# A change to a kernel

A Trainium2 kernel in raw Bass. Each change is traced through the code before it is run; then its result is given, and at the end why.

## The inputs

From the reference program:

~~~python
D_MODEL = 2048
BATCH = 1
SEQ = 256
DEPTH = 1
N_HEADS = 16
HEAD_DIM = 128
D_ATTN = N_HEADS * HEAD_DIM
MOBA_BLOCK = 256
MOBA_TOPK = 3
Q_CHUNK = 16
ROPE_THETA = 500000.0
ROT_DIM = HEAD_DIM // 4
D_RNN = 2048
N_RNN_BLOCKS = 16
RNN_BLOCK = D_RNN // N_RNN_BLOCKS
CONV_WIDTH = 4
LRU_C = 8.0
MEM_LEN = 256
MEM_HEADS = 4
MEM_HEAD_DIM = 128
D_MEM = MEM_HEADS * MEM_HEAD_DIM
D_FF = -(-8 * D_MODEL // (3 * 256)) * 256
IN_WIDTH = 2 * D_RNN + 3 * D_ATTN + 2 * D_MODEL
RMS_EPS = 1e-6
NEG_INF = -1e30
kernel_name = "hawk_moba_gated_hybrid"
_drawn_inputs = setup_inputs
def setup_inputs(seed: int = 0) -> dict:
    key = jax.random.key(seed)
    ks = jax.random.split(key, 32)
    f32 = jnp.float32
    def nrm(k, shape, fan_in):
        return jax.random.normal(k, shape, f32) * (fan_in ** -0.5)
    def gain(k, shape):
        return 1.0 + 0.02 * jax.random.normal(k, shape, f32)
    def bias(k, shape):
        return 0.01 * jax.random.normal(k, shape, f32)
    L = DEPTH
    x = jax.random.normal(ks[0], (BATCH, SEQ, D_MODEL), f32)
    mem = jax.random.normal(ks[1], (BATCH, MEM_LEN, D_MODEL), f32)
    offset = jax.random.randint(ks[2], (BATCH, 1), 0, 1024, dtype=jnp.int32)
    positions = (offset + jnp.arange(SEQ, dtype=jnp.int32)[None, :]).astype(jnp.int32)
    a_init = jax.random.uniform(ks[3], (L, D_RNN), f32, 0.9, 0.999)
    lru_lambda = jnp.log(a_init) - jnp.log1p(-a_init)
    return {
        "x": x,
        "mem": mem,
        "positions": positions,
        "norm_mix_g": gain(ks[4], (L, D_MODEL)),
        "w_in": nrm(ks[5], (L, D_MODEL, IN_WIDTH), D_MODEL),
        "conv_w": nrm(ks[6], (L, CONV_WIDTH, D_RNN), CONV_WIDTH),
        "conv_b": bias(ks[7], (L, D_RNN)),
        "lru_w_a": nrm(ks[8], (L, N_RNN_BLOCKS, RNN_BLOCK, RNN_BLOCK), RNN_BLOCK),
        "lru_b_a": bias(ks[9], (L, D_RNN)),
        "lru_w_i": nrm(ks[10], (L, N_RNN_BLOCKS, RNN_BLOCK, RNN_BLOCK), RNN_BLOCK),
        "lru_b_i": bias(ks[11], (L, D_RNN)),
        "lru_lambda": lru_lambda,
        "w_rnn_proj": nrm(ks[12], (L, D_RNN, D_MODEL), D_RNN),
        "w_attn_proj": nrm(ks[13], (L, D_ATTN, D_MODEL), D_ATTN),
        "w_mix_out": nrm(ks[14], (L, D_MODEL, D_MODEL), D_MODEL),
        "norm_xq_g": gain(ks[15], (L, D_MODEL)),
        "norm_mem_g": gain(ks[16], (L, D_MODEL)),
        "w_xq": nrm(ks[17], (L, D_MODEL, D_MEM), D_MODEL),
        "w_xkv": nrm(ks[18], (L, D_MODEL, 2 * D_MEM), D_MODEL),
        "w_xo": nrm(ks[19], (L, D_MEM, D_MODEL), D_MEM),
        "norm_ffn_g": gain(ks[20], (L, D_MODEL)),
        "w_ffn_gate": nrm(ks[21], (L, D_MODEL, D_FF), D_MODEL),
        "w_ffn_up": nrm(ks[22], (L, D_MODEL, D_FF), D_MODEL),
        "w_ffn_down": nrm(ks[23], (L, D_FF, D_MODEL), D_FF),
        "norm_final_g": gain(ks[24], (D_MODEL,)),
    }
def setup_inputs(seed=0):
    import zlib
    import numpy as np
    out = dict(_drawn_inputs(seed))
    spreads = {}
    factors = {'norm_mix_g': 7.397,
     'conv_b': 7.219,
     'lru_b_a': 8.0,
     'lru_b_i': 8.0,
     'norm_xq_g': 8.0,
     'norm_mem_g': 8.0,
     'norm_ffn_g': 16.387,
     'norm_final_g': 8.076}
    for name, (base, spread) in spreads.items():
        noise = np.random.default_rng([zlib.crc32(name.encode()), seed]).standard_normal(out[name].shape)
        drawn = base * np.exp(spread * noise) if base else spread * noise
        out[name] = __import__('jax').numpy.asarray(drawn.astype(out[name].dtype))
    for name, factor in factors.items():
        out[name] = (out[name] * factor).astype(out[name].dtype)
    return out
~~~

## The kernel

This version passes the check below. Parts that the changes do not touch are left out, as marked.

~~~python
import numpy as np
import concourse.bass as bass
from concourse import mybir
from contextlib import ExitStack
F32 = mybir.dt.float32
F32R = mybir.dt.float32r
I32 = mybir.dt.int32
ALU = mybir.AluOpType
ACT = mybir.ActivationFunctionType
AX = mybir.AxisListType.X
P = 128
SEQ, D, F, MEM = 256, 2048, 5632, 256
TT = SEQ // P
GW = 512
KG = D // GW
NB = GW // P
KT = D // P
# ... lines 18 to 21 left out
CK = 2
CG = KT // CK
# ... lines 24 to 27 left out
ROT = 16
IN_COLS = {"xr": 0, "yr": D, "q": 2 * D, "k": 3 * D, "v": 4 * D, "g_rnn": 5 * D, "g_attn": 6 * D}
# ... lines 30 to 35 left out
for _j in range(KG):
# ... lines 37 to 39 left out
GROUPS += [("q", 0, KT), ("v", 0, KT), ("g_attn", 0, KT)]
for _j in range(1, KG):
    GROUPS += [("k", _j, KT), ("q", _j, KT), ("v", _j, KT), ("g_attn", _j, KT)]
GROUPS += [("attn_out", _j, KT) for _j in range(KG)]
GROUPS += [("mix", _j, KT) for _j in range(KG)]
GROUPS += [("mem_k", 0, KT), ("mem_q", 0, KT), ("mem_v", 0, KT)]
GROUPS += [("cross_out", _j, NB) for _j in range(KG)]
# ... lines 47 to 53 stand in the diff
             ("b", 0): "O0 O1 O3 W2 O5 W4 O7 W6 O8 O9".split(),
             ("b", 2): "O0 O1 W2 O3 W4 O5 T6+7+8+9".split()}
R_SUMS = [int(_step[1:]) for _step in RNN_PLANS[0] if _step[0] == "W"]
K_SUMS = [int(_step[1:]) for _step in KEY_PLAN if _step[0] == "W"]
A_SUMS = [int(_step[1:]) for _step in ATTN_PLAN if _step[0] == "W"]
X_SUMS = [int(_step[1:]) for _step in UP_PLAN if _step[0] == "W"]
F_SUMS = {_part: sorted({int(_step[1:]) for (_of, _j), _plan in DOWN_PLAN.items() if _of == _part for _step in _plan if _step[0] == "W"})
          for _part in ("a", "b")}
N0, GI, END, KIND, STEPS = {}, {}, {}, {}, {}
def steps_of(plan):
    steps = []
    for step in plan:
        if step[0] == "T":
            kps = [int(kp) for kp in step[1:].split("+")]
            steps += [("O", kp, half) for half in range(2) for kp in kps]
            continue
        kp = int(step[1:])
        steps += [("O", kp, 0), ("O", kp, 1)] if step[0] == "O" else [("A", kp, 0), ("B", kp, 1), ("C", kp, None), ("D", kp, None)]
    return steps
PLACED = []
for _stage, _j, _tiles in GROUPS:
# ... lines 75 to 80 stand in the diff
            PLACED.append(((_stage, _j), (_stage, _j + 1), ATTN_PLAN))
    elif _stage != "rnn_out":
        PLACED.append(((_stage, _j), None, _tiles // CK))
    elif _j % 2 == 0:
        PLACED.append(((_stage, _j), (_stage, _j + 1), RNN_PLANS[_j]))
for _part, _groups in (("a", FA), ("b", FB)):
    for _j in range(_groups):
        PLACED.append((("gate_" + _part, _j), ("up_" + _part, _j), FIRST_UP_PLAN if (_part, _j) == ("a", 0) else UP_PLAN))
    for _j in range(0, KG, 2):
# ... lines 90 to 93 left out
        N0[_first], GI[_first], END[_first] = _n, _g, _n + _plan
        _n, _g = _n + _plan, _g + 1
        continue
    STEPS[_first] = steps_of(_plan)
    for _c, (_kind, _kp, _half) in enumerate(STEPS[_first]):
        KIND[_n + _c] = _kind
    N0[_first], GI[_first], GI[_second] = _n, _g, _g + 1
    _n, _g = _n + len(STEPS[_first]), _g + 2
    END[_first], END[_second] = [N0[_first] + max(_c for _c, _step in enumerate(STEPS[_first]) if _step[0] == "O" and _step[2] == _half) + 1 for _half in range(2)]
# ... lines 103 to 109 left out
FIRST_SUM = {_first: next((_kp for _kind, _kp, _ in _steps if _kind == "A"), None) for _first, _steps in STEPS.items()}
def last_sum(first):
    kinds = [kind for kind, _, _ in STEPS[first]]
    return len(kinds) - 1 - kinds[::-1].index("D") if "D" in kinds else None
MEM_AT = [(1, 5), (2, 4), (2, 6), (3, 5)]
LAST_HALVES = [slice(D - GW, D - GW // 2), slice(D - GW // 2, D)]
OUT_PARTS = [slice(0, GW), slice(GW, D - GW), slice(D - GW, D)]
CW, CB, BA, BI, LAM = 0, 4, 5, 6, 7
def build(nc, dram):
    ctx = ExitStack()
    with ctx:
        sems = {}
        def sem(name):
            if name not in sems:
                sems[name] = ctx.enter_context(nc.semaphore(name))
            return sems[name]
        K1 = 1024
        total = 207 * K1 + 16 * K1 - SCRATCH
        ctx.enter_context(nc.sbuf_tensor("arena", [P, total], mybir.dt.uint8))
# ... lines 129 to 142 left out
        XH, XL = region(16 * K1), region(16 * K1)
        xhi, xlo = at("x_hi", XH, [KT, SEQ], F32R), at("x_lo", XL, [KT, SEQ], F32R)
        attn_fold = at("attn_tok", XH, [2, TT, GW])
# ... lines 146 to 148 left out
        U, V, G, S = region(32 * K1), region(32 * K1), region(16 * K1), region(16 * K1)
        vhi, vlo = at("v_hi", V, [KT, SEQ], F32R), at("v_lo", V + 16 * K1, [KT, SEQ], F32R)
# ... lines 151 to 164 left out
        kq_fold = at("kq_tok", U, [2, TT, GW])
        ktok, qtok = kq_fold[:, 0], kq_fold[:, 1]
        vtok = at("v_tok", U + 8 * K1, [TT, GW])
        kT = at("k_T", U + 12 * K1, [NB, SEQ])
        qT = at("q_T", U + 16 * K1, [NB, SEQ])
        prob = at("prob", U + 20 * K1, [NB, 3 * P])
        probT = at("prob_T", U + 26 * K1, [NB, 3 * P])
# ... lines 172 to 174 left out
        sig_attn = at("sig_attn", S, [TT, D])
# ... lines 176 to 178 left out
        fold = at("fold", S, [2, TT, GW])
# ... lines 180 to 183 left out
        STAGE = [region(4 * K1), region(4 * K1)]
        ks_hi = at("x_sums_hi", STAGE[0], [2, 4, P], F32R)
        xs_lo = at("x2_sums_lo", STAGE[1], [2, 4, P], F32R)
# ... lines 187 to 199 left out
        ident, mask, inv_freq = consts[:, 0:P], consts[:, P:3 * P], consts[:, 3 * P:3 * P + ROT]
# ... lines 201 to 217 left out
        rstd = {n: new("rstd_" + n, [TT]) for n in ss}
        hrstd = {n: new("hrstd_" + n, [TT]) for n in ss}
# ... lines 220 to 224 left out
        gps = [ctx.enter_context(nc.psum_tensor(f"group{p}", [P, TT, GW], F32)) for p in range(2)]
        side = [ctx.enter_context(nc.psum_tensor(f"side{p}", [P, NB, SEQ], F32)) for p in range(2)]
        P7, P6, P1, Q5 = [side[i // 2][:, 2 * (i % 2):2 * (i % 2) + 2, :].rearrange("p a b -> p (a b)") for i in range(4)]
# ... lines 228 to 230 left out
        w_used = [sem(f"w_used{s}") for s in range(R)]
        taken = [sem(f"taken{p}") for p in range(2)]
# ... lines 233 to 240 stand in the diff
            return g % 2, g // 2
        def wait_product(engine, end):
            s, used = slot_of(end - 1)
            engine.wait_ge(w_used[s], START + used + 1)
        def wait_taken(engine, g):
            p, before = buf_of(g)
            engine.wait_ge(taken[p], START + before + 1)
        block = ctx.enter_context(nc.Block())
        @block.sync
        def _(sync):
# ... lines 251 to 259 left out
            def pair(first, ws, row0, cols):
                for c, (_, kp, half) in enumerate(STEPS[first]):
                    if half is not None:
                        load(N0[first] + c, ws[half], row0 + kp * CK * P, cols[half])
            def x_pair(c):
                sync.dma_start(xT_in[:, c * CK:(c + 1) * CK, :], dram["x_T"][:, c * CK:(c + 1) * CK, :]).then_inc(sem(f"xT_loaded{c}"), 16)
            w_in = dram["w_in"]
            def in_group(name, j):
                group(N0[name, j], w_in, IN_COLS[name] + j * GW)
            for k, signal in enumerate((sem("first_loaded"), raw_full[0])):
                sync.dma_start(raw[:, 0, k], w_in[k * P:(k + 1) * P, IN_COLS["g_rnn"]:IN_COLS["g_rnn"] + GW]).then_inc(signal, 16)
# ... lines 271 to 275 left out
            for j in range(KG):
# ... lines 277 to 285 left out
                in_group("yr", j)
            in_group("k", 0)
            for q in range(0, KG, 2):
                pair(("rnn_out", q), (dram["w_rnn_proj"],) * 2, 0, (q * GW, (q + 1) * GW))
            for j in range(KG):
                if j == 0:
# ... lines 292 to 299 stand in the diff
                group(N0["mix", j], dram["w_mix_out"], j * GW)
            group(N0["mem_k", 0], dram["w_xkv"], 0)
# ... lines 302 to 310 left out
            for tt in range(TT):
                for done, cols in (("out_first", OUT_PARTS[0]), ("out_last", OUT_PARTS[2])):
                    sync.wait_ge(sem(done), tt + 1)
                    sync.dma_start(dram["out"][tt * P:(tt + 1) * P, cols], xres[:, tt, cols]).then_inc(sem("out_stored"), 16)
            sync.wait_ge(sem("out_stored"), 16 * TT * len(OUT_PARTS))
        @block.gpsimd
        def _(pool):
# ... lines 318 to 321 left out
            chain = [0]
            def then(inst):
                chain[0] += 1
                inst.then_inc(sem("pool_chain"), 1)
                pool.wait_ge(sem("pool_chain"), chain[0])
            def root_of(name):
                pool.wait_ge(sem("var_" + name), 1)
                G_.tensor_tensor(rstd[name][:, :], var[name][:, :], pw[:, :], ALU.pow).then_inc(sem("rstd_" + name), 1)
# ... lines 330 to 354 left out
            pool.wait_ge(sem("folded"), KG // 2)
# ... lines 356 to 365 left out
            for j in range(KG):
                cols = slice(j * GW, (j + 1) * GW)
# ... lines 368 to 374 left out
            pool.wait_ge(sem("folded"), sum(last_sum(first) is not None for first in STEPS if N0[first] < N0["down_b", 0]))
# ... lines 376 to 380 left out
        def _(pe):
# ... lines 382 to 387 left out
            def gemm_of(stage, j, xh, xl, tiles=KT, last=None):
                p, before = buf_of(GI[stage, j])
                for c in range(tiles // CK if last is None else last):
                    yield c
                    if c == 0:
                        pe.wait_ge(taken[p], START + before)
                    s, used = slot_of(N0[stage, j] + c)
                    pe.wait_ge(w_ready[s], START + used + 1)
                    for k in range(CK):
                        kt = c * CK + k
                        for tt in range(TT):
                            tok = slice(tt * P, (tt + 1) * P)
                            done = products(gps[p][:, tt, :], xh[:, kt, tok], xl[:, kt, tok], s, k, kt == 0, kt == tiles - 1)
                    done.then_inc(w_used[s], 1)
            tok0, tok1 = slice(0, P), slice(P, 2 * P)
            def pair_of(first, xh, xl, sh, sl, sums, until=None):
                steps = STEPS[first]
                order = [kp for kind, kp, _ in steps if kind == "A"]
                of_half = [[c for c, (kind, _, h) in enumerate(steps) if kind == "O" and h == half] for half in range(2)]
                opens, closes = [cs[0] for cs in of_half], [cs[-1] for cs in of_half]
                (p0, before0), (p1, before1) = buf_of(GI[first]), buf_of(GI[first] + 1)
                for c, (kind, kp, half) in enumerate(steps[:until]):
                    yield c, kind, kp
                    for h, (p, before) in enumerate(((p0, before0), (p1, before1))):
                        if c == opens[h]:
                            pe.wait_ge(taken[p], START + before)
                    s, used = slot_of(N0[first] + c)
                    pe.wait_ge(w_ready[s], START + used + 1)
                    k0, k1 = kp * CK, kp * CK + 1
                    if kind == "O":
                        p = (p0, p1)[half]
                        for k in range(CK):
                            for tt, tok in enumerate((tok0, tok1)):
                                last = products(gps[p][:, tt, :], xh[:, k0 + k, tok], xl[:, k0 + k, tok], s, k,
                                                c == opens[half] and k == 0, c == closes[half] and k == CK - 1)
                    else:
                        w = sums.index(kp)
                        begin, end = kp == order[0], kp == order[-1]
                    if kind == "A":
                        products(P1, xh[:, k0, tok0], xl[:, k0, tok0], s, 0, begin, end)
                        last = products(gps[p0][:, 0, :], xh[:, k1, tok0], xl[:, k1, tok0], s, 1, False, False)
                    if kind == "B":
                        last = products(gps[p1][:, 0, :], sh[:, w, 3, :], sl[:, w, 3, :], s, 1, False, False)
                    if kind == "C":
                        products(Q5, sh[:, w, 0, :], sl[:, w, 0, :], s, 0, begin, end)
                        last = products(gps[p0][:, 1, :], xh[:, k1, tok1], xl[:, k1, tok1], s, 1, False, False)
                    if kind == "D":
                        products(P7, sh[:, w, 2, :], sl[:, w, 2, :], s, 0, begin, end)
                        last = products(P6, sh[:, w, 1, :], sl[:, w, 1, :], s, 1, begin, end)
                    last.then_inc(w_used[s], 1)
            def transpose(src, dst, done):
                for k in range(NB):
                    for tt in range(TT):
                        last = nc.tensor.transpose(dst[:, k, tt * P:(tt + 1) * P], src[:, tt, k * P:(k + 1) * P], ident)
                last.then_inc(sem(done), 1)
# ... lines 443 to 449 left out
            def first_chunk():
                pe.wait_ge(taken[0], START)
                for kt, (hi, lo, value) in enumerate(((sem("first_hi"), sem("first_lo"), 1), (hi_ready[0], w_ready[0], START + 1))):
                    toks = [slice(tt * P, (tt + 1) * P) for tt in range(TT)]
# ... lines 454 to 486 left out
            for j in range(KG):
# ... lines 488 to 493 left out
                for c in gemm_of("yr", j, xhi, xlo):
                    if c == 1:
                        if j == 0:
                            pe.wait_ge(sem("consts_loaded"), 32)
                        wait_taken(pe, GI["xr", j])
# ... lines 499 to 511 left out
            folds = 0
            for q in range(0, KG, 2):
                first = ("rnn_out", q)
                for c, kind, kp in pair_of(first, vhi, vlo, xs_hi, xs_lo, R_SUMS):
                    if q == 0 and c == 0:
                        pe.wait_ge(sem("rnn_lo"), KG - 1)
                    if kind == "A" and kp == FIRST_SUM[first]:
                        pe.wait_ge(sem("sums_lo"), 1)
                        if folds:
                            pe.wait_ge(sem("folded"), folds)
# ... lines 522 to 527 stand in the diff
                        pass
# ... lines 529 to 543 stand in the diff
                        transpose(qtok, side[1], "q_T_ps")
                    if c == 5:
# ... lines 546 to 548 left out
                        for b in range(NB):
                            nc.tensor.matmul(s0[:, b, :], qT[:, b, 0:P], kT[:, b, 0:P], start=True, stop=True)
# ... lines 551 to 573 stand in the diff
            def res_T(name, g, j):
                wait_taken(pe, g)
                transpose(xres[:, :, j * GW:(j + 1) * GW], side[j % 2], name + "_T")
# ... lines 577 to 592 stand in the diff
                    if j == 0 and c in (2, 3):
                        merge_T(KG - 4 + c)
                    if j > 0 and c == 2:
                        res_T("x1", GI["mix", j - 1], j - 1)
                    if j == 0 and c in (4, 6):
                        pe.wait_ge(sem("merged_lo"), KG - 1 if c == 4 else KG)
# ... lines 599 to 605 left out
            for c in gemm_of("mem_q", 0, xhi, xlo):
                if c == 2:
                    wait_taken(pe, GI["mem_k", 0])
                    transpose(ktok, side[0], "k_T_ps")
            held = CG - R
            for c in gemm_of("mem_v", 0, vhi, vlo, last=held):
                if c == 1:
                    wait_taken(pe, GI["mem_q", 0])
# ... lines 614 to 680 left out
                            pe.wait_ge(sem("sums_lo"), 4)
                            pe.wait_ge(sem("folded"), folds)
# ... lines 683 to 693 left out
                            pe.wait_ge(sem("sums_lo"), sums_made)
                            pe.wait_ge(sem("inner_lo"), inners)
                            pe.wait_ge(sem("folded"), folds)
# ... lines 697 to 703 left out
                    pe.wait_ge(sem("folded"), folds)
# ... lines 705 to 717 left out
        def _(act):
            def splits(n, count):
                for c in range(count):
                    yield c
                    m = n + c + LEAD
                    if m < CHUNKS:
                        s, used = slot_of(m)
                        if m in LOAD_OF:
                            r, turn = raw_of(m)
                            src = raw[:, r]
                            act.wait_ge(raw_full[r], 16 * (turn + 1))
                        else:
                            src = w_sums[:, "CD".index(KIND[m])]
                            act.wait_ge(sem("sum_" + KIND[m]), SUM_OF[m])
                        ks = slice(1, 2) if KIND.get(m) == "B" else slice(0, CK)
                        act.wait_ge(w_used[s], START + used)
                        nc.scalar.activation(whi[:, s, ks], src[:, ks], ACT.Copy).then_inc(hi_ready[s], 1)
            def evac(g, end, dst, scale, func):
# ... lines 736 to 739 left out
                last.then_inc(taken[p], 1)
            def toks(x):
                return [x[:, tt, :] for tt in range(TT)]
            def copy(dst, src, ready, value, done):
                act.wait_ge(sem(ready), value)
                nc.scalar.activation(dst, src, ACT.Copy).then_inc(sem(done), 1)
# ... lines 746 to 753 left out
            def sums_hi(dst, src):
                made[1] += 1
                act.wait_ge(sem("sums"), made[1])
                nc.scalar.activation(dst, src, ACT.Copy).then_inc(sem("sums_hi"), 1)
# ... lines 758 to 764 stand in the diff
                    act.wait_ge(sem("squared"), squared[0])
                for tt in range(TT):
# ... lines 767 to 769 left out
            def first_hi(s):
                act.wait_ge(raw_full[s], 16)
                nc.scalar.activation(whi[:, s], raw[:, s], ACT.Copy).then_inc(hi_ready[s], 1)
# ... lines 773 to 785 left out
            for k, (loaded, value, done) in enumerate(((sem("first_loaded"), 32, sem("first_hi")), (raw_full[0], 16, hi_ready[0]))):
# ... lines 787 to 789 left out
                nc.scalar.activation(xhi[:, k, :], xT_in[:, k, :], ACT.Copy, scale=gains[:, 0, k:k + 1]).then_inc(sem("x_hi"), 1)
                nc.scalar.activation(whi[:, 0, k, :], raw[:, 0, k, :], ACT.Copy).then_inc(done, 1)
# ... lines 792 to 798 left out
            def evac_in(stage, j, dst, scale, func):
                evac(GI[stage, j], END[stage, j], dst, scale, func)
# ... lines 801 to 824 left out
            for j in range(KG):
# ... lines 826 to 851 left out
                for c in splits(N0["yr", j], CG):
# ... lines 853 to 874 left out
                    if c == 7:
# ... lines 876 to 879 left out
                        nc.scalar.activation(rgate[:, :, :], rgate[:, :, :], ACT.Tanh, scale=0.5).then_inc(sem("r_tanh"), 1)
            for c in splits(N0["k", 0], CG):
                rnn_tail(c, KG - 1)
            for q in range(0, KG, 2):
                first = ("rnn_out", q)
                for c in splits(N0[first], len(STEPS[first])):
# ... lines 886 to 888 left out
                    if q == 2 and c == 0:
                        act.wait_ge(sem("angles"), 1)
                        nc.scalar.activation(rope[:, 2], rope[:, 0], ACT.Sin)
                        nc.scalar.activation(rope[:, 3], rope[:, 0], ACT.Sin, scale=0.5).then_inc(sem("sines"), 1)
# ... lines 893 to 896 left out
            def scaled(x, what, j):
                wait_taken(act, GI[what, j])
# ... lines 899 to 904 stand in the diff
                        if c == 5:
                            sums_hi(ks_hi[:, :, :, :], x_sum[:, :, :, :])
                else:
                    first = ("k", j)
# ... lines 909 to 919 stand in the diff
                        else:
# ... lines 921 to 923 left out
                    if c == 3:
# ... lines 925 to 951 stand in the diff
            for q in range(0, KG, 2):
# ... lines 953 to 958 stand in the diff
                        merge_hi(q - 2 + c - 2)
            for j in range(KG):
                for c in splits(N0["mix", j], CG):
# ... lines 962 to 1049 left out
            count = len(STEPS[first])
# ... lines 1051 to 1062 left out
            for tt in range(TT):
# ... lines 1064 to 1068 left out
                cols = OUT_PARTS[1]
# ... lines 1070 to 1073 left out
        def _(dve):
# ... lines 1075 to 1077 left out
            def splits(n, count):
                for c in range(count):
                    yield c
                    m = n + c + LEAD
                    if m < CHUNKS:
                        s, used = slot_of(m)
                        if KIND.get(m) == "A":
                            weight_sums(m)
                        ks = slice(1, 2) if KIND.get(m) == "B" else slice(0, CK)
                        src = raw[:, raw_of(m)[0]] if m in LOAD_OF else w_sums[:, "CD".index(KIND[m])]
                        dve.wait_ge(hi_ready[s], used + 1)
                        V_.tensor_tensor(wlo[:, s, ks], src[:, ks], whi[:, s, ks].bitcast(F32), ALU.subtract).then_inc(w_ready[s], 1)
# ... lines 1090 to 1104 left out
            chain = [0]
            def then(inst):
                chain[0] += 1
                inst.then_inc(sem("vector_chain"), 1)
                dve.wait_ge(sem("vector_chain"), chain[0])
            def marked(inst):
                chain[0] += 1
                inst.then_inc(sem("vector_chain"), 1)
                return chain[0]
            marks = {}
# ... lines 1115 to 1159 left out
            def rnn_tail(c, j):
# ... lines 1161 to 1172 left out
                if c == 4:
                    dve.wait_ge(sem("vector_chain"), marks["ix"])
# ... lines 1175 to 1179 left out
                if c == 5:
                    dve.wait_ge(sem("gelu_tanh"), j + 1)
                    then(V_.scalar_tensor_tensor(yT[:, :, :], gelu[:, :, :], 1.0, yT[:, :, :], ALU.add, ALU.mult))
                    dve.wait_ge(sem("vector_chain"), marks["scanned"])
                    V_.tensor_tensor(yT[:, :, :], yT[:, :, :], conv[:, :, :], ALU.mult).then_inc(sem("rnn_val"), 1)
                if c == 7:
                    dve.wait_ge(sem("rnn_hi"), j + 1)
                    V_.scalar_tensor_tensor(vlo[:, j * NB:(j + 1) * NB, :], yT[:, :, :], 0.5, vhi[:, j * NB:(j + 1) * NB, :].bitcast(F32),
                                            ALU.mult, ALU.subtract).then_inc(sem("rnn_lo"), 1)
# ... lines 1189 to 1192 left out
            def sums_of(dst, src):
                A11, A21, A12, A22 = src[..., 0, 0:P], src[..., 0, P:2 * P], src[..., 1, 0:P], src[..., 1, P:2 * P]
                then(V_.tensor_tensor(dst[..., 0, :], A21, A22, ALU.subtract))
                V_.tensor_tensor(dst[..., 2, :], A21, A11, ALU.subtract)
                then(V_.tensor_tensor(dst[..., 1, :], A11, dst[..., 0, :], ALU.subtract))
                V_.tensor_tensor(dst[..., 3, :], A12, dst[..., 1, :], ALU.subtract).then_inc(sem("sums"), 1)
            def sums_lo(dst, src, hi):
                made[2] += 1
# ... lines 1201 to 1225 stand in the diff
                for c in splits(N0["g_rnn", j], CG):
                    if j > 0:
                        rnn_tail(c, j - 1)
                    elif c % 2 == 0:
                        x_lo((R + c) // 2)
                    elif c == 5:
# ... lines 1232 to 1282 left out
            def gate_rnn(q, half):
# ... lines 1284 to 1286 left out
                cols = slice((q + half) * GW, (q + half + 1) * GW)
                wait_taken(dve, GI["rnn_out", q + half])
                marks["gated"] = marked(V_.scalar_tensor_tensor(gated[:, :, cols], gated[:, :, cols], 1.0, fold[:, half], ALU.add, ALU.mult))
            for q in range(0, KG, 2):
                first = ("rnn_out", q)
                count = len(STEPS[first])
# ... lines 1293 to 1305 left out
            def rotate(x, what, j):
                v = x[:, :, :].rearrange("p t (b d) -> p t b d", d=P)
                x1, x2 = v[:, :, :, 0:ROT], v[:, :, :, ROT:2 * ROT]
                if j == 0:
                    wait_taken(dve, GI[what, j])
# ... lines 1311 to 1315 left out
                V_.tensor_tensor(rt[:, 1], x2, sin[:, :, :, :], ALU.mult)
                V_.tensor_tensor(rt[:, 2], x2, cos[:, :, :, :], ALU.mult)
# ... lines 1318 to 1323 stand in the diff
                        if c == 0:
                            rotate(ktok, "k", j)
                        if c in (1, 2):
                            gate_rnn(KG - 2, c - 1)
                        if c == 4:
                            dve.wait_ge(sem("vector_chain"), marks["gated"])
# ... lines 1330 to 1332 left out
                        if c == 6:
                            sums_lo(xs_lo[:, :, :, :], x_sum[:, :, :, :], ks_hi[:, :, :, :])
                else:
                    first = ("k", j)
# ... lines 1337 to 1346 stand in the diff
                        rotate(qtok, "q", j)
                    if c == 5:
                        dve.wait_ge(sem("scores"), j + 1)
# ... lines 1350 to 1378 stand in the diff
                kts = slice(j * NB, (j + 1) * NB)
                dve.wait_ge(sem("merged_hi"), j + 1)
                V_.scalar_tensor_tensor(mlo[:, kts, :], side[j % 2][:, :, :], 0.5, mhi[:, kts, :].bitcast(F32), ALU.mult, ALU.subtract)\
                    .then_inc(sem("merged_lo"), 1)
            def add_group(g, end, j):
                p, _ = buf_of(g)
                cols = slice(j * GW, (j + 1) * GW)
                wait_product(dve, end)
                V_.tensor_tensor(xres[:, :, cols], xres[:, :, cols], gps[p][:, :, :], ALU.add).then_inc(taken[p], 1)
            for q in range(0, KG, 2):
                first = ("attn_out", q)
                count = len(STEPS[first])
                for c in splits(N0[first], count):
                    fold_rest(first, c)
                    if q == 0 and c == 0:
                        wait_product(dve, END["g_attn", KG - 1])
                        dve.wait_ge(sem("attn_lo"), KG - 1)
# ... lines 1396 to 1401 stand in the diff
                        merge(q - 2 + c)
                    if q > 0 and c in (3, 4):
                        merge_lo(q - 2 + c - 3)
                    if c >= count - 2:
                        half = c - (count - 2)
                        join(first, half, END["attn_out", q + half])
# ... lines 1408 to 1466 left out
                dve.wait_ge(sem("vector_chain"), marks["silu"])
# ... lines 1468 to 1475 left out
            for part, groups in (("a", FA), ("b", FB)):
                for j in range(groups):
                    first = ("gate_" + part, j)
                    summed = 2 * (j - 1) in F_SUMS[part]
                    count = len(STEPS[first])
# ... lines 1481 to 1509 left out
                for q in range(0, KG if part == "a" else KG // 2, 2):
                    first = ("down_" + part, q)
                    count = len(STEPS[first])
                    for c in splits(N0[first], count):
# ... lines 1514 to 1519 left out
                        if last_sum(first) is not None and c in (last_sum(first) + 3, last_sum(first) + 4):
                            tt = c - last_sum(first) - 3
                            cols = xres[:, tt, q * GW:(q + 2) * GW].rearrange("p (h n) -> p h n", h=2)
# ... lines 1523 to 1528 left out
            def gained(j):
                dve.wait_ge(sem("gain_final_loaded"), 16)
                dve.wait_ge(sem("squared"), 2 * KG + j + 1)
                cols = slice(j * GW, (j + 1) * GW)
# ... lines 1533 to 1536 left out
            count = len(STEPS[first])
            for c in splits(N0[first], count):
# ... lines 1539 to 1543 left out
                if c in (last_sum(first) + 3, last_sum(first) + 4):
                    tt = c - last_sum(first) - 3
                    cols = xres[:, tt, q * GW:(q + 2) * GW].rearrange("p (h n) -> p h n", h=2)
# ... lines 1547 to 1605 left out
~~~

## The check

Each version is built for the chip and then run in the instruction-level simulator with its race detector on. The run must end, and the outputs must be finite and agree with the reference within bounds. A version can fail by a data race, a semaphore race, a deadlock, NaN or inf, wrong values, a read of memory that it has not written, or a refusal by the build. The simulator fills memory that was never written with NaN and refuses most reads of bytes that still belong to an earlier tile.

## Change 1, to the kernel above

~~~diff
--- before.py
+++ after.py
@@ -47,7 +47,8 @@
 UP_PLAN = "O0 O1 W3 O2 O4 W5 O6 O7".split()
 RNN_PLANS = {0: "T0+1 O3 W2 O5 W4 O6 O7".split(), 2: "O0 O1 W2 O3 O5 W4 O6 O7".split()}
 ATTN_PLAN = "O0 O1 O2 W3 O4 W5 O6 O7".split()
-KEY_PLAN = "O0 O1 W3 O2 O4 W5 O6 O7".split()
+KEY_PLAN = "O0 O1 O2 W3 O4 W5 O6 O7".split()
+VALUE_PLAN = "O0 O1 O2 O6 W3 O4 W5 O7".split()
 FIRST_UP_PLAN = "O0 O1 O2 W3 O4 W5 O6 O7".split()
 DOWN_PLAN = {("a", 0): "O0 O1 W2 O3 W4 O5 W6 O7 W8 O9 O10 O11".split(),
              ("a", 2): "O0 O1 W2 O3 O5 W4 O7 W6 O9 W8 O10 O11".split(),
@@ -75,6 +76,10 @@
     if _stage == "k" and _j > 0:
         PLACED.append(((_stage, _j), ("q", _j), KEY_PLAN))
     elif _stage == "q" and _j > 0:
+        continue
+    elif _stage == "v":
+        PLACED.append(((_stage, _j), ("g_attn", _j), VALUE_PLAN))
+    elif _stage == "g_attn":
         continue
     elif _stage == "attn_out":
         if _j % 2 == 0:
@@ -233,8 +238,10 @@
         START = 1
         def slot_of(n):
             return n % R, n // R
-        def fold_of(first):
-            return {"k": kq_fold, "attn_out": attn_fold}.get(first[0], fold)
+        def fold_of(first, half):
+            if first[0] == "v":
+                return sig_attn[:, :, first[1] * GW:(first[1] + 1) * GW] if half else vtok[:, :, :]
+            return {"k": kq_fold, "attn_out": attn_fold}.get(first[0], fold)[:, half]
         def raw_of(n):
             return LOAD_OF[n] % RR, LOAD_OF[n] // RR
         def buf_of(g):
@@ -292,8 +299,7 @@
                     in_group("q", j)
                 else:
                     pair(("k", j), (w_in,) * 2, 0, [IN_COLS[name] + j * GW for name in ("k", "q")])
-                in_group("v", j)
-                in_group("g_attn", j)
+                pair(("v", j), (w_in,) * 2, 0, [IN_COLS[name] + j * GW for name in ("v", "g_attn")])
             for q in range(0, KG, 2):
                 pair(("attn_out", q), (dram["w_attn_proj"],) * 2, 0, (q * GW, (q + 1) * GW))
             for j in range(KG):
@@ -522,6 +528,24 @@
                     if q == 0 and (kind == "D" and kp == FIRST_SUM[first] or kp == 6):
                         pe.wait_ge(sem("rnn_lo"), KG)
                 folds += 1
+            def attention_end(c, j):
+                if c == 1:
+                    pe.wait_ge(sem("folded"), folds)
+                    pe.wait_ge(sem("prob"), j + 1)
+                    pt1 = side[1][:, 0:2, :].rearrange("p a (b k) -> p (a b) k", b=2)
+                    for b in range(NB):
+                        nc.tensor.transpose(side[0][:, b, 0:P], prob[:, b, 0:P], ident)
+                        nc.tensor.transpose(side[0][:, b, P:2 * P], prob[:, b, P:2 * P], ident)
+                        last = nc.tensor.transpose(pt1[:, b, :], prob[:, b, 2 * P:3 * P], ident)
+                    last.then_inc(sem("prob_T_ps"), 1)
+                if c == 3:
+                    pe.wait_ge(sem("prob_T"), j + 1)
+                    pe.wait_ge(sem("v_scaled"), j + 1)
+                    for b in range(NB):
+                        v0, v1 = vtok[:, 0, b * P:(b + 1) * P], vtok[:, 1, b * P:(b + 1) * P]
+                        nc.tensor.matmul(side[0][:, b, :], v0, probT[:, b, 0:2 * P], start=True, stop=False)
+                        last = nc.tensor.matmul(side[0][:, b, P:2 * P], v1, probT[:, b, 2 * P:3 * P], start=False, stop=True)
+                    last.then_inc(sem("attn_o"), 1)
             for j in range(KG):
                 if j == 0:
                     for c in gemm_of("q", j, xhi, xlo):
@@ -529,15 +553,18 @@
                 else:
                     first = ("k", j)
                     for c, kind, kp in pair_of(first, xhi, xlo, ks_hi, xs_lo, K_SUMS):
+                        attention_end(c, j - 1)
                         if kind == "A" and kp == FIRST_SUM[first]:
-                            pe.wait_ge(sem("sums_lo"), 2)
                             pe.wait_ge(sem("folded"), folds)
                         if kind == "D" and kp == FIRST_SUM[first]:
                             pe.wait_ge(sem("attn_lo"), j)
                     folds += 1
-                for c in gemm_of("v", j, xhi, xlo):
+                first = ("v", j)
+                for c, kind, kp in pair_of(first, xhi, xlo, ks_hi, xs_lo, K_SUMS):
                     if c == 2:
                         pe.wait_ge(sem("k_rot"), j + 1)
+                        if folds > KG // 2:
+                            pe.wait_ge(sem("folded"), folds)
                         transpose(ktok, side[0], "k_T_ps")
                     if c == 3:
                         pe.wait_ge(sem("q_rot"), j + 1)
@@ -551,23 +578,10 @@
                         for b in range(NB):
                             last = nc.tensor.matmul(side[1][:, b, :], qT[:, b, P:2 * P], kT[:, b, :], start=True, stop=True)
                         last.then_inc(sem("scores"), 1)
-                for c in gemm_of("g_attn", j, xhi, xlo):
-                    if c == 5:
-                        pe.wait_ge(sem("prob"), j + 1)
-                        pt1 = side[1][:, 0:2, :].rearrange("p a (b k) -> p (a b) k", b=2)
-                        for b in range(NB):
-                            nc.tensor.transpose(side[0][:, b, 0:P], prob[:, b, 0:P], ident)
-                            nc.tensor.transpose(side[0][:, b, P:2 * P], prob[:, b, P:2 * P], ident)
-                            last = nc.tensor.transpose(pt1[:, b, :], prob[:, b, 2 * P:3 * P], ident)
-                        last.then_inc(sem("prob_T_ps"), 1)
-                    if c == 7:
-                        pe.wait_ge(sem("prob_T"), j + 1)
-                        wait_taken(pe, GI["v", j])
-                        for b in range(NB):
-                            v0, v1 = vtok[:, 0, b * P:(b + 1) * P], vtok[:, 1, b * P:(b + 1) * P]
-                            nc.tensor.matmul(side[0][:, b, :], v0, probT[:, b, 0:2 * P], start=True, stop=False)
-                            last = nc.tensor.matmul(side[0][:, b, P:2 * P], v1, probT[:, b, 2 * P:3 * P], start=False, stop=True)
-                        last.then_inc(sem("attn_o"), 1)
+                    if kind == "A" and kp == FIRST_SUM[first]:
+                        pe.wait_ge(sem("sums_lo"), 2)
+                        pe.wait_ge(sem("masked"), j + 1)
+                folds += 1
             def merge_T(j):
                 pe.wait_ge(sem("merged"), j + 1)
                 transpose(stage[j % 2], side[j % 2], "merged_T")
@@ -577,16 +591,17 @@
             for q in range(0, KG, 2):
                 first = ("attn_out", q)
                 for c, kind, kp in pair_of(first, vhi, vlo, as_hi, as_lo, A_SUMS):
-                    if q == 0 and c == 0:
-                        pe.wait_ge(sem("attn_lo"), KG - 1)
+                    if q == 0:
+                        attention_end(c, KG - 1)
                     if q > 0 and c in (2, 3):
                         merge_T(q - 2 + c - 2)
                     if kind == "A" and kp == FIRST_SUM[first]:
                         pe.wait_ge(sem("sums_lo"), 3)
-                        pe.wait_ge(sem("folded"), folds)
+                        if q > 0:
+                            pe.wait_ge(sem("folded"), folds)
+                            pe.wait_ge(sem("merged_lo"), q)
+                    if q == 0 and kind == "D" and kp == FIRST_SUM[first]:
                         pe.wait_ge(sem("attn_lo"), KG)
-                        if q > 0:
-                            pe.wait_ge(sem("merged_lo"), q)
                 folds += 1
             for j in range(KG):
                 for c in gemm_of("mix", j, mhi, mlo):
@@ -758,7 +773,7 @@
             def first_fold(first, c):
                 if last_sum(first) is not None and c == last_sum(first) + 1:
                     wait_product(act, N0[first] + c)
-                    nc.scalar.activation(fold_of(first)[:, 0, 0, :], P1, ACT.Copy).then_inc(sem("fold_copied"), 1)
+                    nc.scalar.activation(fold_of(first, 0)[:, 0, :], P1, ACT.Copy).then_inc(sem("fold_copied"), 1)
             squared = [0]
             def squares(src, name, j):
                 if squared[0]:
@@ -899,6 +914,25 @@
                 for tt in range(TT):
                     last = nc.scalar.activation(x[:, tt, :], x[:, tt, :], ACT.Copy, scale=rstd["x"][:, tt:tt + 1])
                 last.then_inc(sem("kq_scaled"), 1)
+            def attention_end(c, j):
+                if c == 0:
+                    wait_taken(act, GI["v", j])
+                    for tt in range(TT):
+                        last = nc.scalar.activation(vtok[:, tt, :], vtok[:, tt, :], ACT.Copy, scale=rstd["x"][:, tt:tt + 1])
+                    last.then_inc(sem("v_scaled"), 1)
+                if c == 1:
+                    act.wait_ge(sem("prob_T_ps"), j + 1)
+                    nc.scalar.activation(probT[:, :, 0:2 * P], side[0][:, :, :], ACT.Copy)
+                    nc.scalar.activation(probT[:, :, 2 * P:3 * P], side[1][:, 0:2, :].rearrange("p a (b k) -> p (a b) k", b=2),
+                                         ACT.Copy).then_inc(sem("prob_T"), 1)
+                if c == 2:
+                    wait_taken(act, GI["g_attn", j])
+                    cols = slice(j * GW, (j + 1) * GW)
+                    for tt in range(TT):
+                        nc.scalar.activation(sig_attn[:, tt, cols], sig_attn[:, tt, cols], ACT.Tanh, scale=hrstd["x"][:, tt:tt + 1])
+                if c == 3:
+                    act.wait_ge(sem("attn_o"), j + 1)
+                    nc.scalar.activation(vhi[:, j * NB:(j + 1) * NB, :], side[0][:, :, :], ACT.Copy).then_inc(sem("attn_hi"), 1)
             for j in range(KG):
                 if j == 0:
                     for c in splits(N0["q", j], CG):
@@ -909,11 +943,14 @@
                     count = len(STEPS[first])
                     for c in splits(N0[first], count):
                         first_fold(first, c)
+                        attention_end(c, j - 1)
                         if c == 5 and j in (1, 2):
                             mem_squares(2 * (j - 1))
                         if c == count - 1:
                             scaled(ktok, "k", j)
-                for c in splits(N0["v", j], CG):
+                first = ("v", j)
+                for c in splits(N0[first], len(STEPS[first])):
+                    first_fold(first, c)
                     if c == 0:
                         if j == 0:
                             evac_in("q", j, toks(qtok), rstd["x"], ACT.Copy)
@@ -925,27 +962,14 @@
                         copy(qT[:, :, :], side[1][:, :, :], "q_T_ps", j + 1, "q_T")
                     if c == 6 and j in (1, 2):
                         mem_squares(2 * (j - 1) + 1)
-                for c in splits(N0["g_attn", j], CG):
-                    if c in (0, 1):
+                    if c in (8, 9):
                         act.wait_ge(sem("neg_max"), j + 1)
-                        for b in range(2 * c, 2 * c + 2):
+                        for b in range(2 * (c - 8), 2 * (c - 8) + 2):
                             for tt, cols in ((0, slice(0, P)), (1, slice(P, 3 * P))):
                                 last = nc.scalar.activation(prob[:, b, cols], prob[:, b, cols], ACT.Exp, scale=ATT_SCALE,
                                                             bias=nmax[:, tt, b:b + 1], accum_out=psum_[:, tt, b:b + 1])
-                        if c == 1:
+                        if c == 9:
                             last.then_inc(sem("prob_exp"), 1)
-                    if c == 2:
-                        evac_in("v", j, toks(vtok), rstd["x"], ACT.Copy)
-                    if c == 5:
-                        act.wait_ge(sem("prob_T_ps"), j + 1)
-                        nc.scalar.activation(probT[:, :, 0:2 * P], side[0][:, :, :], ACT.Copy)
-                        nc.scalar.activation(probT[:, :, 2 * P:3 * P], side[1][:, 0:2, :].rearrange("p a (b k) -> p (a b) k", b=2),
-                                             ACT.Copy).then_inc(sem("prob_T"), 1)
-                    if c == 7:
-                        act.wait_ge(sem("attn_o"), j + 1)
-                        nc.scalar.activation(vhi[:, j * NB:(j + 1) * NB, :], side[0][:, :, :], ACT.Copy).then_inc(sem("attn_hi"), 1)
-                    if c == CG - 1:
-                        evac_in("g_attn", j, [sig_attn[:, tt, j * GW:(j + 1) * GW] for tt in range(TT)], hrstd["x"], ACT.Tanh)
             def merge_hi(j):
                 act.wait_ge(sem("merged_T"), j + 1)
                 nc.scalar.activation(mhi[:, j * NB:(j + 1) * NB, :], side[j % 2][:, :, :], ACT.Copy, scale=0.5).then_inc(sem("merged_hi"), 1)
@@ -953,6 +977,8 @@
                 first = ("attn_out", q)
                 for c in splits(N0[first], len(STEPS[first])):
                     first_fold(first, c)
+                    if q == 0:
+                        attention_end(c, KG - 1)
                     if q == 0 and c == 1:
                         sums_hi(as_hi[:, :, :, :], attn_sum[:, :, :, :])
                     if q > 0 and c in (2, 3):
@@ -1201,25 +1227,25 @@
                 dve.wait_ge(sem("sums_hi"), made[2])
                 V_.tensor_tensor(dst, src, hi.bitcast(F32), ALU.subtract).then_inc(sem("sums_lo"), 1)
             def fold_rest(first, c):
-                at_, fold = last_sum(first), fold_of(first)
+                at_, fold = last_sum(first), [fold_of(first, half) for half in range(2)]
                 if at_ is not None and c == at_ + 1:
                     made[3] += 1
                     dve.wait_ge(sem("fold_copied"), made[3])
                     wait_product(dve, N0[first] + c)
-                    then(V_.tensor_tensor(fold[:, 1, 0, :], fold[:, 0, 0, :], P6, ALU.subtract))
-                    then(V_.tensor_tensor(fold[:, 0, 1, :], fold[:, 1, 0, :], P7, ALU.subtract))
-                if at_ is not None and c == at_ + 2:
-                    V_.tensor_tensor(fold[:, 1, 1, :], Q5, fold[:, 0, 1, :], ALU.subtract)
-                    then(V_.tensor_tensor(fold[:, 1, 0, :], Q5, fold[:, 1, 0, :], ALU.subtract))
+                    then(V_.tensor_tensor(fold[1][:, 0, :], fold[0][:, 0, :], P6, ALU.subtract))
+                    then(V_.tensor_tensor(fold[0][:, 1, :], fold[1][:, 0, :], P7, ALU.subtract))
+                if at_ is not None and c == min(at_ + 2, len(STEPS[first]) - 2):
+                    V_.tensor_tensor(fold[1][:, 1, :], Q5, fold[0][:, 1, :], ALU.subtract)
+                    then(V_.tensor_tensor(fold[1][:, 0, :], Q5, fold[1][:, 0, :], ALU.subtract))
                     dve.sem_inc(sem("folded"), 1)
             def join(first, half, end):
                 p, _ = buf_of(GI[first] + half)
-                fold = fold_of(first)
+                fold = fold_of(first, half)
                 wait_product(dve, end)
                 if last_sum(first) is None:
-                    V_.tensor_copy(fold[:, half], gps[p][:, :, :]).then_inc(taken[p], 1)
+                    V_.tensor_copy(fold, gps[p][:, :, :]).then_inc(taken[p], 1)
                 else:
-                    V_.tensor_tensor(fold[:, half], fold[:, half], gps[p][:, :, :], ALU.add).then_inc(taken[p], 1)
+                    V_.tensor_tensor(fold, fold, gps[p][:, :, :], ALU.add).then_inc(taken[p], 1)
             V_.memset(xTp[:, :, :], 0.0).then_inc(sem("pad_zero"), 1)
             lo_prologue()
             for j in range(KG):
@@ -1318,6 +1344,11 @@
                 then(V_.tensor_tensor(rt[:, 3], x1, sin[:, :, :, :], ALU.mult))
                 V_.tensor_tensor(x1, rt[:, 0], rt[:, 1], ALU.subtract)
                 V_.tensor_tensor(x2, rt[:, 2], rt[:, 3], ALU.add).then_inc(sem(what + "_rot"), 1)
+            def attention_end(c, j):
+                if c == 4:
+                    dve.wait_ge(sem("attn_hi"), j + 1)
+                    V_.tensor_tensor(vlo[:, j * NB:(j + 1) * NB, :], side[0][:, :, :], vhi[:, j * NB:(j + 1) * NB, :].bitcast(F32), ALU.subtract)\
+                        .then_inc(sem("attn_lo"), 1)
             for j in range(KG):
                 if j == 0:
                     for c in splits(N0["q", j], CG):
@@ -1337,10 +1368,14 @@
                     count = len(STEPS[first])
                     for c in splits(N0[first], count):
                         fold_rest(first, c)
+                        attention_end(c, j - 1)
                         if c >= count - 2:
                             half = c - (count - 2)
                             join(first, half, END[("k", "q")[half], j])
-                for c in splits(N0["v", j], CG):
+                first = ("v", j)
+                count = len(STEPS[first])
+                for c in splits(N0[first], count):
+                    fold_rest(first, c)
                     if c == 0 and j > 0:
                         rotate(ktok, "k", j)
                     if c == 1:
@@ -1350,29 +1385,24 @@
                         s0 = side[0][:, 0:2, :].rearrange("p a (b k) -> p (a b) k", b=2)
                         V_.tensor_tensor(prob[:, :, 0:P], s0, mask[:, P:2 * P].unsqueeze(1).to_broadcast([P, NB, P]), ALU.add)
                         V_.tensor_tensor(prob[:, :, P:3 * P], side[1][:, :, :], mask.unsqueeze(1).to_broadcast([P, NB, 2 * P]), ALU.add)\
-                            .then_inc(sem("vector_chain"), 1)
-                        chain[0] += 1
-                        marks["masked"] = chain[0]
+                            .then_inc(sem("masked"), 1)
                     if c == 7:
-                        dve.wait_ge(sem("vector_chain"), marks["masked"])
+                        dve.wait_ge(sem("masked"), j + 1)
                         V_.tensor_reduce(smax[:, 0, :], prob[:, :, 0:P], AX, ALU.max)
                         then(V_.tensor_reduce(smax[:, 1, :], prob[:, :, P:3 * P], AX, ALU.max))
                         V_.tensor_scalar(nmax[:, :, :], smax[:, :, :], -ATT_SCALE, None, ALU.mult).then_inc(sem("neg_max"), 1)
-                for c in splits(N0["g_attn", j], CG):
-                    if c == 2:
+                    if c == 12:
                         dve.wait_ge(sem("prob_exp"), j + 1)
                         then(V_.reciprocal(rsum[:, :, :], psum_[:, :, :]))
                         V_.tensor_tensor(prob[:, :, 0:P], prob[:, :, 0:P], rsum[:, 0, :].unsqueeze(2).to_broadcast([P, NB, P]), ALU.mult)
                         V_.tensor_tensor(prob[:, :, P:3 * P], prob[:, :, P:3 * P], rsum[:, 1, :].unsqueeze(2).to_broadcast([P, NB, 2 * P]), ALU.mult)\
                             .then_inc(sem("prob"), 1)
-                    if c == 7:
-                        dve.wait_ge(sem("attn_hi"), j + 1)
-                        V_.tensor_tensor(vlo[:, j * NB:(j + 1) * NB, :], side[0][:, :, :], vhi[:, j * NB:(j + 1) * NB, :].bitcast(F32), ALU.subtract)\
-                            .then_inc(sem("attn_lo"), 1)
+                    if c >= count - 2:
+                        half = c - (count - 2)
+                        join(first, half, END[("v", "g_attn")[half], j])
             def merge(j):
                 cols = slice(j * GW, (j + 1) * GW)
                 wait_taken(dve, GI["attn_out", j])
-                wait_taken(dve, GI["g_attn", KG - 1])
                 then(V_.scalar_tensor_tensor(stage[j % 2][:, :, :], sig_attn[:, :, cols], 1.0, attn_fold[:, j % 2], ALU.add, ALU.mult))
                 V_.tensor_tensor(stage[j % 2][:, :, :], stage[j % 2][:, :, :], gated[:, :, cols], ALU.add).then_inc(sem("merged"), 1)
             def merge_lo(j):
@@ -1396,6 +1426,8 @@
                         picked = [v[:, :, :].rearrange("p (j b) t -> p j b t", b=NB)[:, 1:3, 2:4, :].bitcast(F32) for v in (vhi, vlo)]
                         then(V_.tensor_tensor(attn_both[:, :, :, :], picked[0], picked[1], ALU.add))
                         sums_of(attn_sum, attn_both)
+                    if q == 0:
+                        attention_end(c, KG - 1)
                     if q == 0 and c == 2:
                         sums_lo(as_lo[:, :, :, :], attn_sum[:, :, :, :], as_hi[:, :, :, :])
                     if q > 0 and c in (0, 1):
~~~

### Trace

1. The diff in order.
 - Plans: `KEY_PLAN` moves W3 behind O2; new `VALUE_PLAN`.
 - `PLACED`: each ("v", j) is paired with ("g_attn", j), and the g_attn entry is skipped.
 - `fold_of(first, half)`: v folds into `vtok`, g_attn into its columns of `sig_attn`.
 - Sync: v and g_attn load through `pair`.
 - PE: `attention_end` (c 1 and 3) is moved into the next k pair or attn_out 0; v runs in `pair_of` with waits on `masked` and `folded`; the `attn_lo` waits move.
 - ACT: `attention_end` scales `vtok`, copies `probT`, applies tanh in place, writes `vhi`; exp moves to v c 8, 9.
 - DVE: `fold_rest` and `join` use the new fold form, with a `min`; `attention_end` writes `vlo`; `masked` becomes its own semaphore; `merge` loses one wait.

2. Plan arithmetic. `VALUE_PLAN`: O0, O1, O2, O6 are c 0-7; W3 is A8 B9 C10 D11; O4 is 12, 13; W5 is 14-17; O7 is 18, 19. Count is 20 and `last_sum` 17. END is N0+19 for v and N0+20 for g_attn. `KEY_PLAN`: W3 at 6-9, O4 10-11, W5 12-15, O6 16-17, O7 18-19, `last_sum` 15. Both plans sum kp 3 and 5, so `K_SUMS` = [3, 5] indexes the same `ks_hi` and `xs_lo` entries. All eight kp occur once in each. GI still advances by two for v and g_attn, so the buffer parities are unchanged.

3. Does the fold finish before the join in the short tail? In v, `c == at_ + 1` is 18 and `min(at_ + 2, len - 2)` is min(19, 18) = 18. Both fold parts run at c 18, before `join` of half 0 in the same body. The third and fourth subtractions are followed by `then`, and VectorE's queue is strict FIFO by the Trainium skill's PSUM page. The wait on the later one is a completion wait, and `join` sees the finished fold. For k the min is min(17, 18) = 17; for RNN_PLANS and UP_PLAN, two or more O steps follow the last W, so the min changes nothing. Closed.

4. Are the fold operands whole and legal? `vtok[:, :, :]` is [P, 2, 512] and `sig_attn[:, :, cols]` is [P, 2, 512] with a row step of 2048. `fold_of(first, 0)[:, 0, :]` is [P, 512] and P1 is [P, 512]. Each DVE subtraction has one PSUM input, so the one-PSUM-tensor rule holds.

5. `sig_attn` and `fold` both start at S. Can the v0 fold overwrite rnn data still wanted? `gate_rnn(KG - 2, c - 1)` reads `fold` on DVE at q0 c 1 and 2, and DVE waits for `marks["gated"]` at c 4. The first `sig_attn` write is DVE's at v0 c 18. ACT touches it only after `wait_taken(act, GI["g_attn", j])`. Closed.

6. Side banks in v, first trip (folds = 2). P7 and P6 are the banks of side[0], P1 and Q5 those of side[1]. At c 2 PE waits `k_rot` ≥ 1 and skips the `folded` wait. Could rnn folds still be reading? DVE does rnn folds, then `rotate(ktok)` at q0 c 0, whose last instruction raises `k_rot`; the folds are earlier in that FIFO. At c 5 scores fill both sides. A at c 8 waits `masked` ≥ 1, raised by the second of two DVE reads of the scores. P1, Q5, P7 and P6 are then free. The old chain count and `marks["masked"]` were dropped together, so `vector_chain` still matches `chain[0]`.

7. Sum operands. `sums_lo` ≥ 2 is waited at v0 A, before the first `sh`/`sl` read at B. DVE raises it at q0 c 6, behind `sums_hi`. v0 precedes k1, so dropping the wait in k loses nothing. The stage buffers over `ks_hi` and `xs_lo` are first filled by `merge` at q = 2, after `wait_taken` on attn_out, hence after v3 on PE.

8. Side banks in k1 (folds = 3). At c 1 PE waits `folded` ≥ 3 and `prob` ≥ 1, then transposes into side[0] and the first bank of side[1]. ACT copies both and raises `prob_T`; PE waits it at c 3. A at c 6 overwrites P1, read before `prob_T`. C at c 8 overwrites Q5, whose last readers finished by `folded`. D at c 9 waits `attn_lo` ≥ 1, behind ACT's and DVE's reads of side[0]. Next, v1 c 2 waits `folded` ≥ 4. Middle trip k2: `folded` ≥ 5 and `attn_lo` ≥ 2, the same pattern.

9. `vtok` life. Join half 0 at v c 18 raises `taken`; ACT at k c 0 waits it, scales in place and raises `v_scaled`; PE waits `v_scaled` ≥ j+1 before the value matmuls. The next write is ACT's P1 copy at v(j+1) c 18; ACT had waited `attn_o` ≥ j+1 at c 3. DVE writes behind `attn_hi` and `fold_copied`. Likewise `prob` is rewritten at v(j+1) c 5, after DVE's `attn_hi` wait, which lies behind the PE transposes. `probT` is rewritten only after ACT's `attn_o` wait.

10. Does an engine wait on its own future? In v: DVE c 5 needs PE c 5; DVE c 7 raises `neg_max`; ACT c 9 consumes it and raises `prob_exp`; DVE c 12 consumes that and raises `prob` for PE at the next c 1. At k: ACT c 0 needs DVE's v c 18, ACT c 2 needs DVE's v c 19, ACT c 1 needs PE c 1, DVE c 4 needs ACT c 3, which needs PE c 3. Each points back or to the same c with weights already split by the lead. ACT's C split trails DVE's A split by two chunks, as in the k plan. `opens[1]` of v0 waits for q0's buffer, freed by ACT at v0 c 0. No cycle.

11. Last trip, attn_out 0. PE lost its `attn_lo` ≥ 3 wait at c 0, but k3's D already waited `attn_lo` ≥ 3. Blocks kt 0-11 serve O0-O5; kt 12-15 are read at O6, c 16, after D at c 9 waits `attn_lo` ≥ 4. That wait also protects side[0]. A's `folded` wait for q = 0 is covered at c 1. DVE's `attn_sum` reads only j = 1, 2, behind `attn_lo` ≥ 3.
 Could `attn_both`, `attn_sum`, `as_hi` or `as_lo` lie on `prob`, `probT` or `vtok`, now live past END of g_attn 3? Their address lines are left out. The printed U buffers fill 8+4+4+4+6+6 = 32 KiB of U; beyond that this stays unseen. `attn_fold` is on XH, whose x reads end in v3, before any attn_out product.

12. `merge` lost its g_attn wait. Does anything order the ACT tanh before it? Tanh for j = 3 is at ACT c 2; `attn_hi` comes at c 3 in the same strict FIFO; DVE waits `attn_hi` ≥ 4 at attn_out 0 c 4; `merge(0)` runs at q = 2. Closed. Values: tanh takes hrstd on raw sums and `vtok` takes rstd, as the evacuations did.

13. Counters. `made[3]` rises once per fold, as `fold_copied` does, including v. The pool's final `folded` total is computed from STEPS and its first wait is KG // 2 = 2, the rnn folds. Later PE waits use `folds`, incremented after each v.

14. Weighing. No printed line leads to a fault. The riskiest new access is D of attn_out 0 and of each k pair overwriting side[0] while the attention output is there; `pe.wait_ge(sem("attn_lo"), ...)` closes it. The residue is unseen buffer aliasing in the widened attention tail. The forecast is a pass.

Verdict before the run: it passes the check (chance of passing: 85 in 100).

### Result

The version passed the check. It also gave the right result on a Trainium2 chip.

## Why change 1 passed

A near version failed with a data race:

~~~text
RaceCondition: Single-core race (core 0)
READ(v_tok_79) without proper synchronization with prior op WRITE(v_tok_79) which is DVE instruction #405, but this READ is only synchronized with DVE instructions through #404.
Prior Instruction I-13968 : DVE TensorTensor wait:S[w_used2]>=44 out=[dt.float32@v_tok_79_set:[[1024, 128], [1, 1024]]] in=[dt.float32@v_tok_79_set:[[1024, 128], [1, 1024]], dt.float32@group0_set:[[1024, 128], [1, 1024]]] op=AluOpType.add  update:S[taken0]++1
[cut]
~~~

From that version to this one:

~~~diff
--- before.py
+++ after.py
@@ -1235,5 +1235,5 @@
                     then(V_.tensor_tensor(fold[1][:, 0, :], fold[0][:, 0, :], P6, ALU.subtract))
                     then(V_.tensor_tensor(fold[0][:, 1, :], fold[1][:, 0, :], P7, ALU.subtract))
-                if at_ is not None and c == at_ + 2:
+                if at_ is not None and c == min(at_ + 2, len(STEPS[first]) - 2):
                     V_.tensor_tensor(fold[1][:, 1, :], Q5, fold[0][:, 1, :], ALU.subtract)
                     then(V_.tensor_tensor(fold[1][:, 0, :], Q5, fold[1][:, 0, :], ALU.subtract))
~~~

The place most easily broken is the fold at the end of `VALUE_PLAN`. Its last sum step is c 17 of 20 and only O7 (c 18, 19) follows, so `join` of half 0 runs at c 18. The line `c == min(at_ + 2, len(STEPS[first]) - 2)` gives min(19, 18) = 18. `fold_rest` stands before `join` in the loop body, so both fold parts are issued, with the chain wait of `then`, before the join adds `gps` into `vtok`.

The near version had `c == at_ + 2`, which is 19. The join at c 18 then wrote `vtok` first. The message's prior write matches it: `v_tok_79` plus `group0`, raising `taken0`, an add. The reader is cut; likely it is `V_.tensor_tensor(fold[1][:, 1, :], Q5, fold[0][:, 1, :], ALU.subtract)`, which nothing makes wait for that add. By the code it would also subtract a sum that already holds the group's product (values not run).

The rule comes from the code: the fold must read its half-0 intermediate before the join changes it in place. The need for a wait comes from the message and from the Trainium skill's VectorE page, which says a same-engine read after write is not made safe by the DRAIN.

The trace in hindsight. The forecast was right, and step 3 decided it: it computes 18 for both and sets the fold before the join. Step 14 names side[0] as the riskiest place; the near run shows a break at step 3's line.

Step 6, "At c 5 scores fill both sides": the DVE lines read `side[0][:, 0:2, :]` and all of `side[1]`, three of the four banks; P6 holds no scores.

Step 11, "serve O0-O5": `ATTN_PLAN` has W3 and W5; the kt range 0-11 for kp 0-5 is right.

Step 11 rested on left-out addresses of `attn_both`, `attn_sum`, `as_hi` and `as_lo`. The simulator pass settles that doubt for the checker, and the chip gave the right result.

To carry over. When a pair's plan is changed so that fewer steps follow the last sum, compute the chunk of each fold part and of each in-place join, and check that every fold read of the half comes before the join that adds into it.
